# A change to a kernel

A Trainium2 kernel in raw Bass. Each change is traced through the code before it is run; then its result is given, and at the end why.

## The inputs

From the reference program:

~~~python
D_MODEL = 1024
BATCH = 1
SEQ = 256
DEPTH = 1
N_MIXERS = 3
CONF_CONV_WIDTH = 31
POOL_WINDOWS = (2, 4, 8, 16)
POOL_GROUPS = len(POOL_WINDOWS)
POOL_GROUP_DIM = D_MODEL // POOL_GROUPS
SHORT_CONV_WIDTH = 3
FFN_CONV_WIDTH = 3
D_FF = 2816
RMS_EPS = 1e-6
LN_EPS = 1e-5
N_A = (DEPTH + N_MIXERS - 1) // N_MIXERS
N_B = (DEPTH + N_MIXERS - 2) // N_MIXERS
N_C = (DEPTH + N_MIXERS - 3) // N_MIXERS
DEPTH_2 = 2
CHUNK = 64
N_MEM = 256
HEAD_DIM = 64
MIX_WIDTH = (D_MODEL * 3) // 4
N_MIX_HEADS = MIX_WIDTH // HEAD_DIM
MEM_WIDTH = D_MODEL - MIX_WIDTH
N_MEM_HEADS = MEM_WIDTH // HEAD_DIM
DECAY_LORA = 64
AAA_LORA = 64
GATE_LORA = 128
Q_BLOCK = 128
N_MIXERS_2 = 2
N_RWKV = (DEPTH_2 + 1) // 2
N_SB = DEPTH_2 // 2
ALPHA = (2 * DEPTH_2) ** 0.25
BETA = (8 * DEPTH_2) ** -0.25
LNX_EPS = 64e-5
RWKV_SHIFT = 3 * MIX_WIDTH + DECAY_LORA + AAA_LORA + GATE_LORA
RWKV_IN = RWKV_SHIFT + MEM_WIDTH
SB_IN = 3 * MIX_WIDTH + MEM_WIDTH
_drawn_inputs = setup_inputs
def setup_inputs(seed=0):
    out = dict(first_inputs(seed))
    for name, value in second_inputs(seed + 1).items():
        if name != "x":
            out[name + "_2"] = value
    return out
def setup_inputs(seed=0):
    import zlib
    import numpy as np
    out = dict(_drawn_inputs(seed))
    spreads = {}
    factors = {'norm_pre_mix': 3.3,
     'norm_post_mix': 3.123,
     'norm_post_ffn': 3.879,
     'a_pw1_b': 7.69,
     'a_dw_b': 4.049,
     'a_ln_g': 2.985,
     'a_ln_b': 8.0,
     'a_pw2_b': 5.195,
     'f_dw_b': 6.976,
     'rwkv_w_up_2': 8.0,
     'rwkv_k_k_2': 4.919,
     'rwkv_k_a_2': 2.982,
     'rwkv_lnx_g_2': 8.0,
     'rwkv_lnx_b_2': 8.0}
    for name, (base, spread) in spreads.items():
        noise = np.random.default_rng([zlib.crc32(name.encode()), seed]).standard_normal(out[name].shape)
        drawn = base * np.exp(spread * noise) if base else spread * noise
        out[name] = __import__('jax').numpy.asarray(drawn.astype(out[name].dtype))
    for name, factor in factors.items():
        out[name] = (out[name] * factor).astype(out[name].dtype)
    return out
~~~

## The kernel

This version passes the check below. Parts that the changes do not touch are left out, as marked.

~~~python
import math
from contextlib import ExitStack
import concourse.bass as bass
from concourse import mybir
F32 = mybir.dt.float32
F32R = mybir.dt.float32r
ALU = mybir.AluOpType
ACT = mybir.ActivationFunctionType
AX_X = mybir.AxisListType.X
P = 128
SEQ, D, DFF = 256, 1024, 2816
NT = SEQ // P
# ... lines 13 to 18 left out
C = 768
MT6 = C // P
HD = 64
NH, NMH = C // HD, 4
NMEM = 256
CHUNK = 64
ALPHA = 4.0 ** 0.25
DECAY = math.exp(-0.5)
RMS_EPS, LN_EPS, LNX_EPS = 1e-6, 1e-5, 64e-5
MOD_COLS = 256
MOD_SLOTS = 4
# ... lines 30 to 36 stand in the diff
        self.sem, self.total, self.count, self.todo = sem, 0, {}, []
    def events(self, names):
        assert not self.todo, self.todo
        self.todo = list(names)
        self.count = {n: self.total + i + 1 for i, n in enumerate(self.todo)}
        self.total += len(self.todo)
        assert len(self.count) == len(self.todo)
    def up(self, name):
        assert self.todo and self.todo[0] == name, (self.todo[:1], name)
        self.todo.pop(0)
        return self.sem
    def at(self, name):
        return self.count[name]
class Steps:
    def __init__(self, sem):
        self.sem, self.n = sem, 0
    def mark(self, ins):
        self.n += 1
        ins.then_inc(self.sem, 1)
        return self.n
    def step(self, eng, ins):
        self.mark(ins)
        eng.wait_ge(self.sem, self.n)
# ... lines 60 to 62 left out
        self.loaded, self.hi_done, self.lo_done, self.used = sems
# ... lines 64 to 72 left out
        for cols, view, src in self.chunks[g]:
            dst = self.raw[:, g % 2, cols[0]:cols[1]]
            sp.dma_start(dst.rearrange(view[0], **view[1]) if view else dst, src).then_inc(self.loaded[g % 2], 16)
    def split_hi(self, act, g):
        act.wait_ge(self.loaded[g % 2], self.load_no[g])
        if g >= 2:
            act.wait_ge(self.used, g - 1)
        act.activation(self.parts[:, g % 2, 0], self.raw[:, g % 2], ACT.Copy).then_inc(self.hi_done, 1)
    def split_lo(self, dve, g):
        dve.wait_ge(self.hi_done, g + 1)
        dve.tensor_tensor(self.parts[:, g % 2, 1], self.raw[:, g % 2], self.parts[:, g % 2, 0].bitcast(F32),
                          ALU.subtract).then_inc(self.lo_done, 1)
    def wait_split(self, pe, g):
        pe.wait_ge(self.lo_done, g + 1)
    def wait_used(self, eng, g):
        eng.wait_ge(self.used, g + 1)
    def part(self, g, which, lo, hi):
        return self.parts[:, g % 2, which, lo:hi]
def mm3(pe, out, lhs, rhs, start, stop):
    pe.matmul(out, lhs[0], rhs[0], start=start, stop=False)
    pe.matmul(out, lhs[0], rhs[1], start=False, stop=False)
    return pe.matmul(out, lhs[1], rhs[0], start=False, stop=stop)
# ... lines 95 to 106 left out
    first, at = {}, 0
    for name, n, _ in table:
# ... lines 109 to 111 left out
def weight_chunks(A):
    ring_a, ring_b, first = [], [], {}
# ... lines 114 to 135 left out
    wide = lambda n: [[(256 * c, 256 * c + 256)] for c in range(n)]
# ... lines 137 to 140 left out
    for i in range(2):
# ... lines 142 to 148 stand in the diff
        ffn(("ffn2", i), A["ffn2_w_gate_2"][i], A["ffn2_w_up_2"][i], A["ffn2_w_down_2"][i])
    return ring_a, ring_b, first
def build_program(nc, A, out):
    with ExitStack() as ctx:
# ... lines 153 to 162 left out
        actT = sb("actT", [P, 2, KD, SEQ], F32R)
# ... lines 164 to 169 left out
        ident = sb("ident", [P, P])
        head_ones = sb("head_ones", [P, P])
# ... lines 172 to 174 left out
        small = sb("small", [P, 112])
        _, first_col, n_params = param_table()
        par = sb("par", [P, n_params])
        arena_words = nc.sbuf_bytes_remaining // 4 - 16
        arena = sb("arena", [P, arena_words])
        ps = ctx.enter_context(nc.psum_tensor("ps", [P, 8, 512], F32))
# ... lines 181 to 193 left out
        def col(name, i=0):
            return par[:, first_col[name] + i:first_col[name] + i + 1]
# ... lines 196 to 201 left out
        ring_a = Ring(a_raw, a_parts, ([sem("a_loaded0"), sem("a_loaded1")], sem("a_hi_done"), sem("a_lo_done"),
                                       sem("a_used")), chunks_a)
        ring_b = Ring(b_raw, b_parts, ([sem("b_loaded0"), sem("b_loaded1")], sem("b_hi_done"), sem("b_lo_done"),
                                       sem("b_used")), chunks_b)
        dve_steps, act_steps, pool_steps = Steps(sem("dve_steps")), Steps(sem("act_steps")), Steps(sem("pool_steps"))
# ... lines 207 to 217 left out
        mem_pe, mem_act, mem_dve = signal("mem_pe"), signal("mem_act"), signal("mem_dve")
        norm_pe, norm_act, norm_dve = signal("norm_pe"), signal("norm_act"), signal("norm_dve")
        pe_out, pe_in = signal("pe_out"), signal("pe_in")
        act_out, dve_out = signal("act_out"), signal("dve_out")
# ... lines 222 to 254 left out
        def block_low(dve, i, t, yb):
# ... lines 256 to 258 left out
            dve.tensor_scalar(x_tok[:, t, HALF[0]], yb[:, t, HALF[0]], stats[:, t, 12:13], stats[:, t, 14:15],
                              ALU.subtract, ALU.mult).then_inc(low_ready[t], 1)
        def block_high(act, i, t, yb):
            act.wait_ge(shift_out[t], i)
            act.activation(x_tok[:, t, HALF[1]], yb[:, t, HALF[1]], ACT.Identity, bias=stats[:, t, 15:16],
                           scale=stats[:, t, 14:15]).then_inc(high_ready[t], 1)
        def turned_at(i, t, k):
# ... lines 266 to 271 stand in the diff
                for k in range(4 * h, 4 * h + 4):
                    ins = pe.transpose(turned_at(i, t, k), x_tok[:, t, k * P:(k + 1) * P], ident[:])
                ins.then_inc(token_turned[t], 1)
        def token_view(yb, t):
            return yb[:, t].rearrange("p (k n) -> p k n", k=KD)
        def tokens_act(act, i, t, yb, norm):
            act.wait_ge(token_turned[t], 2 * i + 1)
            w, src = slice(t * P, (t + 1) * P), turned_tok[:, t]
            if norm is not None:
                for k in range(4):
                    ins = act.activation(token_view(yb, t)[:, k], src[:, k], ACT.Identity, bias=col("ln_b", norm * KD + k),
                                         scale=col("ln_g", norm * KD + k))
# ... lines 284 to 868 left out
        def ffn_stage(name, conv, norm, hand, next_a, next_b, take):
# ... lines 870 to 882 left out
            BODY = NF // 2
# ... lines 884 to 895 left out
            with nc.Block() as block:
# ... lines 897 to 1029 left out
                def down_pe(pe, q, j, start, stop):
# ... lines 1031 to 1034 left out
                    ins.then_inc(ring_b.used, 1)
                @block.tensor
# ... lines 1037 to 1042 stand in the diff
                    with pe.Fori(1, BODY - 2) as j:
# ... lines 1044 to 1052 left out
                    tiles = [(q, j) for j in (BODY - 2, BODY - 1) for q in range(2)]
# ... lines 1054 to 1057 left out
                    for (t, n), tile in early + late:
                        if tile not in waited:
                            down_wait(pe, *tile)
                            waited.add(tile)
                        if (t, n) == BLOCKS[3] and tile == tiles[2] and not last:
                            turn_tokens(pe, hand, 0)
                        ins = down_block(pe, *tile, t, n, False, tile == tiles[-1])
                        if (t, n) == BLOCKS[3]:
# ... lines 1066 to 1071 stand in the diff
                        take[0](act)
# ... lines 1073 to 1213 left out
        FFN_SOURCES = {"ffn": ffn_views(A["f_up_w"][0][:, 0:DFF], A["f_up_w"][0][:, DFF:2 * DFF], A["f_down_w"][0])}
# ... lines 1215 to 1217 left out
        MEM_N = NMH * NT
        mem_scores = ps[:, 4:8, :].rearrange("p b (t m) -> p (b t) m", t=NT)
        mem_bank = lambda h: 2 * (h % 2) + h // 2
        neg_max, total, inv = (small[:, i * MEM_N:(i + 1) * MEM_N] for i in range(3))
# ... lines 1222 to 1225 left out
        def mem_scores_pe(pe, mqT):
            pe.wait_ge(mem_act.sem, mem_act.at("queries"))
            for h in range(NMH):
                r = slice((h % 2) * HD, (h % 2) * HD + HD)
                for t in range(NT):
                    ins = pe.matmul(mem_scores[:, 2 * mem_bank(h) + t], mqT[r, h // 2, t * P:(t + 1) * P],
                                    memkT[r, h // 2, :], start=True, stop=True)
            ins.then_inc(mem_pe.up("scores"), 1)
        def mem_turn_pe(pe, probs):
            pe.wait_ge(mem_dve.sem, mem_dve.at("probs"))
            for h in range(NMH):
                for m in range(2):
                    for t in range(NT):
                        ins = pe.transpose(turned[:, 2 * h + m, t * P:(t + 1) * P],
                                           probs[:, 2 * mem_bank(h) + t, m * P:(m + 1) * P], ident[:])
            ins.then_inc(mem_pe.up("probsT"), 1)
        def mem_out_pe(pe, probsT):
            pe.wait_ge(mem_act.sem, mem_act.at("probsT"))
            pe.wait_ge(mem_dve.sem, mem_dve.at("probsT"))
# ... lines 1245 to 1250 left out
        def mem_exp_act(act, probs):
            act.wait_ge(mem_dve.sem, mem_dve.at("max"))
            for i in range(MEM_N):
                ins = act.activation(probs[:, i], mem_scores[:, i], ACT.Exp, bias=neg_max[:, i:i + 1],
                                     accum_out=total[:, i:i + 1])
            ins.then_inc(mem_act.up("exp"), 1)
        def mem_probsT_act(act, probsT):
            act.wait_ge(mem_pe.sem, mem_pe.at("probsT"))
            act.activation(probsT[:, 0:4], turned[:, 0:4], ACT.Copy).then_inc(mem_act.up("probsT"), 1)
        def mem_hi_act(act):
            act.wait_ge(mem_pe.sem, mem_pe.at("out"))
            act.activation(actT[:, 0, 6:8], ps[:, 6:8, 0:SEQ], ACT.Copy).then_inc(mem_act.up("hi"), 1)
        def mem_max_dve(dve):
            dve.wait_ge(mem_pe.sem, mem_pe.at("scores"))
            dve.tensor_reduce(neg_max, mem_scores, AX_X, ALU.max, negate=True).then_inc(mem_dve.up("max"), 1)
        def mem_probs_dve(dve, probs):
            dve.wait_ge(mem_act.sem, mem_act.at("exp"))
            dve_steps.step(dve, dve.reciprocal(inv, total))
            dve.tensor_tensor(probs, probs, inv.unsqueeze(2).to_broadcast([P, MEM_N, NMEM]),
                              ALU.mult).then_inc(mem_dve.up("probs"), 1)
        def mem_probsT_dve(dve, probsT):
            dve.wait_ge(mem_pe.sem, mem_pe.at("probsT"))
            dve.tensor_copy(probsT[:, 4:8], turned[:, 4:8]).then_inc(mem_dve.up("probsT"), 1)
        def mem_lo_dve(dve):
            dve.wait_ge(mem_act.sem, mem_act.at("hi"))
            dve.tensor_tensor(actT[:, 1, 6:8], ps[:, 6:8, 0:SEQ],
                              actT[:, 0, 6:8].bitcast(F32), ALU.subtract).then_inc(mem_dve.up("lo"), 1)
        def output_stage(i, hand, got_norm):
# ... lines 1279 to 1285 left out
            with nc.Block() as block:
                @block.sync
                def _(sp):
                    for g in range(g0 + 2, g0 + 4 + 2):
                        ring_a.load(sp, g)
                        if g == g0 + 3:
                            load_row(sp, 0, norm_row("g", got_norm))
                            load_row(sp, 1, norm_row("b", got_norm))
                @block.scalar
                def _(act):
                    for c in range(2, 5):
                        act.wait_ge(ring_a.loaded[(g0 + c) % 2], ring_a.load_no[g0 + c])
                        if c > 2:
                            act.wait_ge(ring_a.used, g0 + (2 if c == 3 else 1))
                        act.activation(parts_of(c, 0), a_raw[:, (g0 + c) % 2], ACT.Copy).then_inc(ring_a.hi_done, 1)
                    norm_act_side(act, hand, yb, 1.0, norm)
# ... lines 1302 to 1317 left out
                def _(pe):
                    for c in range(2):
# ... lines 1320 to 1323 left out
                        ins.then_inc(ring_a.used, 1)
                    ring_a.wait_split(pe, g0 + 2)
                    for t, n in BLOCKS[:3]:
                        down_chunk(pe, parts_of, 2, t, n)
                    ring_a.wait_split(pe, g0 + 3)
                    for t, n in BLOCKS[:3]:
                        down_chunk(pe, parts_of, 3, t, n).then_inc(acc_done, 1)
# ... lines 1331 to 1336 stand in the diff
                w = [parts_of(c, s)[:, (k % 2) * D + n * 512:(k % 2) * D + n * 512 + 512] for s in range(2)]
                ins = mm3(pe, acc[t][:, HALF[n]], [actT[:, s, k, t * P:(t + 1) * P] for s in range(2)], w,
                          k == 0, k == KD - 1)
            return ins
        def rwkv_stages(take):
            z, mqT, lora, g_up, SIG, CUM, Av, KK, BON = carve(
                (20, SEQ), (2, SEQ), (C,), (C,), (MT6, SEQ), (MT6, SEQ), (MT6, SEQ), (MT6, SEQ), (MT6, SEQ))
# ... lines 1344 to 1376 stand in the diff
                @block.gpsimd
                def _(pool):
                    def select(view, base, cm, pattern):
# ... lines 1380 to 1385 stand in the diff
                        view = level_mask[l].rearrange("p (B h w) -> p B h w", h=2, w=b)[:, :, 1]
                        pool_steps.step(pool, pool.memset(view, 1.0))
# ... lines 1388 to 1398 left out
                    for h in range(2):
                        r = slice(h * HD, (h + 1) * HD)
# ... lines 1401 to 1581 stand in the diff
                      used):
# ... lines 1583 to 1658 left out
            with nc.Block() as block:
                @block.tensor
                def _(pe):
# ... lines 1662 to 1674 left out
                    def squares(p, b, lhs, rhs):
                        for mm in range(H6):
                            for c in range(2):
                                ins = pe.matmul(bank(b)[half[c], mm], lhs[half[c], p, mm], rhs[half[c], p, mm],
                                                start=True, stop=True)
# ... lines 1680 to 1685 stand in the diff
                                pe.wait_ge(dve_out.sem, dve_out.at((("S", 1), 0)))
# ... lines 1687 to 1751 left out
                                pe.wait_ge(dve_out.sem, dve_out.at((("S", 0), T) if c else (("S", 1), T - 1)))
# ... lines 1753 to 1792 left out
                def _(act):
                    def square(T):
                        act.wait_ge(dve_out.sem, dve_out.at(("cen", T)))
                        act.activation(SQ.rearrange("p a b c -> p (a b c)"), O.rearrange("p m a d -> p (m a d)"),
                                       ACT.Square).then_inc(act_out.up(("sq", T)), 1)
# ... lines 1798 to 1801 left out
                    def affine_out(T, two, ms):
                        act.wait_ge(pe_out.sem, pe_out.at(("nt", T)))
                        for m in ms:
                            ins = act.activation(V[:, m, T * P:(T + 1) * P], two[:, m * P:(m + 1) * P], ACT.Identity,
# ... lines 1806 to 1811 stand in the diff
                        for i in range(2):
                            act.wait_ge(pe_out.sem, pe_out.at(("tr", T, i)))
                            two = ps[:, 2 * i:2 * i + 2, :].rearrange("p b n -> p (b n)")
                            act.activation(tok[i], two[:, 0:C], ACT.Copy).then_inc(act_out.up(("tok", T, i)), 1)
                        for p in range(2):
# ... lines 1817 to 1819 left out
                            act.activation(LT[:, p], bank(p), ACT.Copy).then_inc(act_out.up(("LT", T, p)), 1)
# ... lines 1821 to 1871 left out
                def _(dve):
                    wide = lambda s: s.unsqueeze(2).to_broadcast([P, NH, HD])
                    def norm_sum(T):
                        dve.wait_ge(dve_out.sem, dve_out.at(("O", T, 1)))
                        dve.tensor_reduce(hs[0], Oh, AX_X, ALU.add).then_inc(dve_out.up(("sum", T)), 1)
                        dve.wait_ge(dve_out.sem, dve_out.at(("sum", T)))
                        dve.tensor_scalar(hs[0], hs[0], 1.0 / HD, None, ALU.mult).then_inc(dve_out.up(("mean", T)), 1)
                    def norm_centre(T):
                        dve.wait_ge(dve_out.sem, dve_out.at(("mean", T)))
                        dve.tensor_tensor(Oh, Oh, wide(hs[0]), ALU.subtract).then_inc(dve_out.up(("cen", T)), 1)
# ... lines 1882 to 1885 left out
                    def norm_scale(T):
                        dve.wait_ge(act_out.sem, act_out.at(("std", T)))
# ... lines 1888 to 1893 stand in the diff
                            dve.wait_ge(pe_out.sem, pe_out.at(("tr", T, i)))
                            two = ps[:, 2 * i:2 * i + 2, :].rearrange("p b n -> p (b n)")
                            dve.tensor_copy(tok[i], two[:, 0:C]).then_inc(dve_out.up(("tok", T, i)), 1)
# ... lines 1897 to 1939 left out
                                dve.wait_ge(pe_out.sem, pe_out.at((("S", c), T)))
# ... lines 1941 to 1967 left out
        def stick_stages(take):
# ... lines 1969 to 1980 left out
            with nc.Block() as block:
                @block.sync
                def _(sp):
                    for g in range(g0 + 2, g0 + 10 + 2):
                        ring_a.load(sp, g)
                @block.gpsimd
                def _(pool):
# ... lines 1988 to 1993 left out
                    pool_steps.step(pool, pool.affine_select(out=not_before, in_=not_before, compare_op=ALU.is_ge,
                                                             fill=0.0, base=0, pattern=[[1, P]], channel_multiplier=-1))
# ... lines 1996 to 2001 stand in the diff
                        ring_a.wait_split(pe, g)
                        i = c - 1
                        if i >= 4:
                            pe.wait_ge(act_steps.sem, act_at[c - 4])
                        for n in range(2):
                            for k in order:
                                if c == 0 and n == 0:
                                    wait_tokens(pe, k, got)
# ... lines 2010 to 2083 left out
                            pe.wait_ge(dve_out.sem, dve_out.at(("lo", m - 2)))
                        elif m == 1:
                            pe.wait_ge(mem_dve.sem, mem_dve.at("lo"))
# ... lines 2087 to 2139 left out
                    dve.wait_ge(dve_out.sem, dve_out.at("last"))
# ... lines 2141 to 2186 left out
            def _(sp):
                sp.wait_ge(out_stored, 16 * 2 * NT)
# ... lines 2189 to 2216 left out
~~~

## The check

Each version is built for the chip and then run in the instruction-level simulator with its race detector on. The run must end, and the outputs must be finite and agree with the reference within bounds. A version can fail by a data race, a semaphore race, a deadlock, NaN or inf, wrong values, a read of memory that it has not written, or a refusal by the build. The simulator fills memory that was never written with NaN and refuses most reads of bytes that still belong to an earlier tile.

## Change 1, to the kernel above

~~~diff
--- before.py
+++ after.py
@@ -30,7 +30,8 @@
 MOD_ORDER = [0, 4, 1, 5, 2, 6, 3, 7, 12, 16, 13, 17, 14, 18, 15, 19, 8, 9, 10, 11, 20, 21, 22, 23]
 QUAD = 32
 SHIFT_LEN = SEQ + TAPS - SHIFTS
-RWKV_ORDER = [3, 4, 5, 9, 0, 1, 2, 6, 7, 8]
+RWKV_CHUNKS = [[(2304, 2432)], [(2432, 2560)]] + [[(256 * i, 256 * i + 256)] for i in (3, 4, 5, 10, 0, 1, 2, 6, 7, 8)]
+RWKV_TILES = [[18], [19], [6, 7], [8, 9], [10, 11], [], [0, 1], [2, 3], [4, 5], [12, 13], [14, 15], [16, 17]]
 ACH, BCH = 2048, 1024
 class Signal:
     def __init__(self, sem):
@@ -142,7 +143,7 @@
         ffn(("ffn1", i), A["ffn1_w_gate_2"][i], A["ffn1_w_up_2"][i], A["ffn1_w_down_2"][i])
         if i == 0:
             w = A["rwkv_w_in_2"][0]
-            up("rwkv_in", w, [[(2560, 2688)], [(2688, 2816)]] + [wide(10)[i] for i in RWKV_ORDER])
+            up("rwkv_in", w, RWKV_CHUNKS)
         else:
             up("sb_in", A["sb_w_in_2"][0], wide(10)[9:] + wide(10)[:9])
         rows2(("w_out", i), A["w_out_2"][i])
@@ -266,6 +267,9 @@
             if i and t == 0 and k >= 6:
                 return ps[:, 0, (k - 6) * P:(k - 5) * P]
             return turned_tok[:, t, k]
+        def keep_busy(pe, n):
+            for _ in range(n):
+                pe.matmul(ps[:, 1, 0:P], ident[:], ident[:], start=True, stop=True)
         def turn_tokens(pe, i, t):
             for h, ready in enumerate((low_ready[t], high_ready[t])):
                 pe.wait_ge(ready, i + 1)
@@ -1037,6 +1041,7 @@
                 def _(pe):
                     if take is not None:
                         turn_tokens(pe, got, 1)
+                        keep_busy(pe, 7)
                     up_pe(pe, 0, 0)
                     up_pe(pe, 1, 0)
                     down_pe(pe, 0, 0, True, False)
@@ -1066,6 +1071,8 @@
                             ins.then_inc(ring_b.used, 1)
                         elif tile == tiles[-1]:
                             ins.then_inc(acc_done, 1)
+                    if not last:
+                        keep_busy(pe, 14)
                 @block.scalar
                 def _(act):
                     if take is not None:
@@ -1331,6 +1338,7 @@
                     down_chunk(pe, parts_of, 2, *BLOCKS[3]).then_inc(ring_a.used, 1)
                     turn_tokens(pe, hand, 0)
                     down_chunk(pe, parts_of, 3, *BLOCKS[3]).then_inc(ring_a.used, 1)
+                    keep_busy(pe, 14)
             return take_tokens(hand, yb, norm)
         def down_chunk(pe, parts_of, c, t, n):
             for k in range(2 * c, 2 * c + 2):
@@ -1344,33 +1352,45 @@
             R, K, V = (z[:, MT6 * i:MT6 * (i + 1)] for i in range(3))
             low, lowg = z[:, 18], z[:, 19]
             used = (20 + 2) * SEQ + 2 * C + 5 * MT6 * SEQ
+            reset_at = []
             reset = gate_m[:, C:D]
             mk = rows_all[:].rearrange("p a n -> p (a n)")[:, 0:16 * P].rearrange("p (m n) -> p m n", n=P)
             level_mask = [mk[:, l] for l in range(6)]
             pair_mask, below, upto = mk[:, 6], mk[:, 7], mk[:, 8]
             one_minus_mu, one_minus_ka = small[:, 24:44], small[:, 44:50]
+            norm_sum, norm_inv = small[:, 64:88], small[:, 88:112]
+            w_end = small[:, 0:24].rearrange("p (m c) -> p m c", m=MT6)
+            Winv, key = KK, V
+            wide = V.rearrange("p m t -> p (m t)").rearrange("p (t m d) -> p t m d", t=NT, m=MT6)
+            queries = 5
             g0 = sec["rwkv_in"]
             got = take[2]
-            z_tile = [2 * i + n for i in RWKV_ORDER for n in range(2)]
+            z_tile = [m for tiles in RWKV_TILES for m in tiles]
             act_out.events([("z", m) for m in z_tile])
             expect_memory()
-            mem_at = 22 * SEQ + 2 * C
-            probs, probsT = (arena[:, mem_at + i * 2048:mem_at + (i + 1) * 2048].rearrange("p (a b) -> p a b", a=8)
+            probs, probsT = (arena[:, used + i * 2048:used + (i + 1) * 2048].rearrange("p (a b) -> p a b", a=8)
                              for i in range(2))
             dve_out.events(["mu"] + [("z", m) for m in z_tile])
-            norm_act.events(["square", "kk", "root", "low", "decay", "rate"])
-            norm_pe.events(["sum", "decay", "rate"])
-            norm_dve.events(["sum", "kk", "cum", "cumx"])
+            norm_pe.events(["decay", "rate", "sum", "spread", "bonus"])
+            norm_act.events(["low", "decay", "lowg", "rate", "square", "root", "wide", "factor", "Wex", "Winv", "W"])
+            norm_dve.events(["cum", "sum", "cumx", "inv", "kk", "k", "q", "aw", "bb", "rk", "kb", "rw", "bon"])
             sum_of = [ps[:, 4 + m // 2, (m % 2) * SEQ:(m % 2 + 1) * SEQ] if m < 4 else ps[:, 2 + m, SEQ:2 * SEQ]
                       for m in range(MT6)]
-            load_at = 16 * 3
+            bonus = ps[:, 0:3, :].rearrange("p b (m t) -> p (b m) t", m=2)
             lora_loaded = sem("lora_loaded")
+            def chunk_bank(c):
+                return ps[:, c % 4, :].rearrange("p (n t) -> p n t", n=2)
+            def wait_read(eng, c):
+                if c == queries:
+                    eng.wait_ge(mem_act.sem, mem_act.at("queries"))
+                else:
+                    eng.wait_ge(dve_out.sem, dve_out.at(("z", RWKV_TILES[c][-1])))
             with nc.Block() as block:
                 @block.sync
                 def _(sp):
                     for g in range(g0 + 2, g0 + 12 + 2):
                         ring_a.load(sp, g)
-                        if g == g0 + 4:
+                        if g == g0 + 2:
                             sp.dma_start(lora[0:HD], A["rwkv_w_up_2"][0]).then_inc(lora_loaded, 16)
                             sp.dma_start(lora[HD:P], A["rwkv_a_up_2"][0]).then_inc(lora_loaded, 16)
                             sp.dma_start(g_up, A["rwkv_g_up_2"][0]).then_inc(lora_loaded, 16)
@@ -1380,6 +1400,9 @@
                         pool_steps.step(pool, pool.affine_select(out=view, in_=view, compare_op=ALU.is_ge, fill=0.0,
                                                                  base=base, pattern=pattern, channel_multiplier=cm))
                     take[4](pool)
+                    pool_steps.step(pool, pool.memset(reset, 1.0))
+                    pool_steps.step(pool, pool.memset(reset.rearrange("p (c w) -> p c w", w=CHUNK)[:, :, 0:1], 0.0))
+                    reset_at.append(pool_steps.n)
                     pool_steps.step(pool, pool.memset(mk[:, 0:9], 0.0))
                     for l in range(6):
                         b = 1 << l
@@ -1401,181 +1424,218 @@
                         if h:
                             pool_steps.step(pool, pool.tensor_copy(mk[r, 0:9, 0:HD], mk[r, 0:9, HD:P]))
                         pool_steps.step(pool, pool.tensor_copy(mk[r, 9, 0:HD], ident[r, r]))
-                    pool_steps.step(pool, pool.memset(reset, 1.0))
-                    pool_steps.step(pool, pool.memset(reset.rearrange("p (c w) -> p c w", w=CHUNK)[:, :, 0:1], 0.0))
-                masks_made = pool_steps.n
                 @block.tensor
                 def _(pe):
-                    turn_tokens(pe, got, 1)
-                    for c in range(12):
-                        g = g0 + c
+                    def project(c):
                         order = K_TURNED if c == 0 else range(KD)
-                        ring_a.wait_split(pe, g)
-                        if c >= 6:
-                            pe.wait_ge(dve_out.sem, dve_out.at(("z", z_tile[2 * (c - 6) + 1])))
+                        ring_a.wait_split(pe, g0 + c)
+                        if c >= 4:
+                            wait_read(pe, c - 4)
                         width = 256 if c >= 2 else P
-                        bank = (c - 2) % 4 if c >= 2 else 4 + c
                         for n in range(width // P):
                             for k in order:
-                                if c == 0 and n == 0:
+                                if c == 0:
                                     wait_tokens(pe, k, got)
-                                w = [ring_a.part(g, s, k * width + n * P, k * width + n * P + P) for s in range(2)]
-                                ins = mm3(pe, ps[:, bank, n * SEQ:(n + 1) * SEQ], w, [actT[:, s, k] for s in range(2)],
+                                w = [ring_a.part(g0 + c, s, k * width + n * P, k * width + n * P + P) for s in range(2)]
+                                ins = mm3(pe, chunk_bank(c)[:, n], w, [actT[:, s, k] for s in range(2)],
                                           k == order[0], k == order[-1])
                         ins.then_inc(ring_a.used, 1)
-                        if c == 2:
-                            mem_scores_pe(pe, mqT)
-                        elif c == 4:
-                            mem_turn_pe(pe, probs)
-                        elif c == 5:
-                            mem_out_pe(pe, probsT)
-                        elif c == 6:
-                            pe.wait_ge(norm_act.sem, norm_act.at("square"))
-                            for m in range(MT6):
-                                ins = pe.matmul(sum_of[m], head_ones[:], BON[:, m], start=True, stop=True)
-                            ins.then_inc(norm_pe.up("sum"), 1)
-                        elif c in (9, 10):
-                            r, name, before = ((slice(0, HD), "decay", "low"), (slice(HD, P), "rate", "decay"))[c - 9]
-                            pe.wait_ge(norm_act.sem, norm_act.at(before))
-                            if c == 9:
-                                pe.wait_ge(norm_dve.sem, norm_dve.at("sum"))
-                                pe.wait_ge(lora_loaded, 48)
-                            for m in range(MT6):
-                                ins = pe.matmul(sum_of[m], lora[r, m * P:(m + 1) * P], low[r], start=True, stop=True)
-                            ins.then_inc(norm_pe.up(name), 1)
+                    def low_rank(r, name):
+                        for m in range(MT6):
+                            ins = pe.matmul(sum_of[m], lora[r, m * P:(m + 1) * P], low[r], start=True, stop=True)
+                        ins.then_inc(norm_pe.up(name), 1)
+                    turn_tokens(pe, got, 1)
+                    keep_busy(pe, 7)
+                    project(0)
+                    project(1)
+                    project(2)
+                    pe.wait_ge(lora_loaded, 48)
+                    pe.wait_ge(norm_act.sem, norm_act.at("low"))
+                    low_rank(slice(0, HD), "decay")
+                    project(3)
+                    pe.wait_ge(norm_act.sem, norm_act.at("decay"))
+                    low_rank(slice(HD, P), "rate")
+                    project(4)
+                    project(5)
+                    pe.wait_ge(norm_act.sem, norm_act.at("square"))
+                    for t in range(NT):
+                        for m in range(MT6):
+                            at = t * NH + 2 * m
+                            ins = pe.matmul(ps[:, 4, at:at + 2], BON[:, m, t * P:(t + 1) * P], head_ones[:, 0:P:HD],
+                                            start=True, stop=True)
+                    ins.then_inc(norm_pe.up("sum"), 1)
+                    project(6)
+                    pe.wait_ge(norm_act.sem, norm_act.at("wide"))
+                    for m in range(MT6):
+                        for t in range(NT):
+                            ins = pe.matmul(sum_of[m][:, t * P:(t + 1) * P], wide[:, t, m], ident[:],
+                                            start=True, stop=True)
+                    ins.then_inc(norm_pe.up("spread"), 1)
+                    project(7)
+                    pe.wait_ge(norm_dve.sem, norm_dve.at("kk"))
+                    mem_scores_pe(pe, mqT)
+                    project(8)
+                    project(9)
+                    project(10)
+                    mem_turn_pe(pe, probs)
+                    project(11)
+                    pe.wait_ge(norm_dve.sem, norm_dve.at("rk"))
+                    wait_read(pe, 10)
+                    for m in range(MT6):
+                        ins = pe.matmul(bonus[:, m], head_ones[:], BON[:, m], start=True, stop=True)
+                    ins.then_inc(norm_pe.up("bonus"), 1)
+                    mem_out_pe(pe, probsT)
                 @block.scalar
                 def _(act):
+                    def take_out(c):
+                        ring_a.wait_used(act, g0 + c)
+                        if c == queries:
+                            act.activation(mqT, chunk_bank(c), ACT.Copy, scale=HD ** -0.5)\
+                               .then_inc(mem_act.up("queries"), 1)
+                        for n, m in enumerate(RWKV_TILES[c]):
+                            act.activation(z[:, m], chunk_bank(c)[:, n], ACT.Copy, scale=one_minus_mu[:, m:m + 1])\
+                               .then_inc(act_out.up(("z", m)), 1)
+                    def next_hi(c):
+                        ring_a.split_hi(act, g0 + c)
+                    def sigmoids(dst, name, bias):
+                        act.wait_ge(norm_pe.sem, norm_pe.at(name))
+                        for m in range(MT6):
+                            ins = act.activation(dst[:, m], sum_of[m], ACT.Sigmoid, bias=col(bias, m))
+                        ins.then_inc(norm_act.up(name), 1)
                     take[0](act)
+                    next_hi(1)
                     act.wait_ge(dve_out.sem, dve_out.at("mu"))
-                    for c in range(1, 13):
-                        if c < 12:
-                            ring_a.split_hi(act, g0 + c)
-                        if c == 4:
-                            mem_exp_act(act, probs)
-                        elif c == 6:
-                            mem_probsT_act(act, probsT)
-                        elif c == 8:
-                            act.wait_ge(norm_dve.sem, norm_dve.at("sum"))
-                            act.activation(BON, BON, ACT.Sqrt).then_inc(norm_act.up("root"), 1)
-                        if c >= 2:
-                            ring_a.wait_used(act, g0 + c - 1)
-                        if c == 2:
-                            act.activation(mqT, ps[:, 4:6, 0:SEQ], ACT.Copy, scale=HD ** -0.5)\
-                               .then_inc(mem_act.up("queries"), 1)
-                        for n in range(2 if c >= 3 else 0):
-                            m = z_tile[2 * (c - 3) + n]
-                            act.activation(z[:, m], ps[:, (c - 3) % 4, n * SEQ:(n + 1) * SEQ],
-                                           ACT.Copy, scale=one_minus_mu[:, m:m + 1]).then_inc(act_out.up(("z", m)), 1)
-                        if c == 5:
-                            act.wait_ge(dve_out.sem, dve_out.at(("z", 2 * MT6 - 1)))
-                            for m in range(MT6):
-                                ins = act.activation(BON[:, m], K[:, m], ACT.Square, scale=col("k_k", m))
-                            ins.then_inc(norm_act.up("square"), 1)
-                        elif c == 6:
-                            for m in range(MT6):
-                                ins = act.activation(KK[:, m], K[:, m], ACT.Copy, scale=col("k_k", m))
-                            ins.then_inc(norm_act.up("kk"), 1)
-                        elif c == 8:
-                            act.wait_ge(dve_out.sem, dve_out.at(("z", 18)))
-                            act.activation(low[0:HD], low[0:HD], ACT.Tanh).then_inc(norm_act.up("low"), 1)
-                        elif c in (10, 12):
-                            dst, name, bias = ((SIG, "decay", "w0"), (Av, "rate", "a0"))[(c - 10) // 2]
-                            act.wait_ge(norm_pe.sem, norm_pe.at(name))
-                            for m in range(MT6):
-                                ins = act.activation(dst[:, m], sum_of[m], ACT.Sigmoid, bias=col(bias, m))
-                            ins.then_inc(norm_act.up(name), 1)
+                    take_out(0)
+                    next_hi(2)
+                    act.wait_ge(dve_out.sem, dve_out.at(("z", 18)))
+                    act.activation(low[0:HD], low[0:HD], ACT.Tanh).then_inc(norm_act.up("low"), 1)
+                    take_out(1)
+                    next_hi(3)
+                    take_out(2)
+                    next_hi(4)
+                    sigmoids(SIG, "decay", "w0")
+                    act.wait_ge(dve_out.sem, dve_out.at(("z", 19)))
+                    act.activation(lowg, lowg, ACT.Sigmoid).then_inc(norm_act.up("lowg"), 1)
+                    take_out(3)
+                    next_hi(5)
+                    sigmoids(Av, "rate", "a0")
+                    take_out(4)
+                    next_hi(6)
+                    act.wait_ge(dve_out.sem, dve_out.at(("z", 11)))
+                    for m in range(MT6):
+                        ins = act.activation(BON[:, m], K[:, m], ACT.Square, scale=col("k_k", m))
+                    ins.then_inc(norm_act.up("square"), 1)
+                    take_out(queries)
+                    next_hi(7)
+                    act.wait_ge(norm_dve.sem, norm_dve.at("sum"))
+                    act.activation(norm_sum, norm_sum, ACT.Sqrt).then_inc(norm_act.up("root"), 1)
+                    act.wait_ge(norm_dve.sem, norm_dve.at("inv"))
+                    act.activation(wide.rearrange("p t m (h d) -> p (t m h) d", h=2),
+                                   norm_inv.unsqueeze(2).to_broadcast([P, NT * NH, HD]), ACT.Copy)\
+                       .then_inc(norm_act.up("wide"), 1)
+                    act.wait_ge(norm_act.sem, norm_act.at("rate"))
+                    for m in range(MT6):
+                        ins = act.activation(BON[:, m], Av[:, m], ACT.Identity, bias=one_minus_ka[:, m:m + 1],
+                                             scale=col("k_a", m))
+                    ins.then_inc(norm_act.up("factor"), 1)
+                    take_out(6)
+                    next_hi(8)
+                    act.wait_ge(norm_dve.sem, norm_dve.at("cumx"))
+                    act.activation(SIG, SIG, ACT.Exp, scale=-DECAY).then_inc(norm_act.up("Wex"), 1)
+                    act.activation(Winv, CUM, ACT.Exp, scale=DECAY).then_inc(norm_act.up("Winv"), 1)
+                    act.wait_ge(norm_act.sem, norm_act.at("Winv"))
+                    act.activation(CUM, CUM, ACT.Exp, scale=-DECAY).then_inc(norm_act.up("W"), 1)
+                    take_out(7)
+                    next_hi(9)
+                    take_out(8)
+                    next_hi(10)
+                    mem_exp_act(act, probs)
+                    act.wait_ge(norm_dve.sem, norm_dve.at("bb"))
+                    take_out(9)
+                    next_hi(11)
+                    take_out(10)
+                    mem_probsT_act(act, probsT)
+                    take_out(11)
                 @block.vector
                 def _(dve):
+                    def mix(c):
+                        for n, m in enumerate(RWKV_TILES[c]):
+                            dve.wait_ge(act_out.sem, act_out.at(("z", RWKV_TILES[c][-1])))
+                            src = chunk_bank(c)[:, n, 0:SEQ - 1]
+                            dve.scalar_tensor_tensor(z[:, m, 1:SEQ], src, col("mu", m), z[:, m, 1:SEQ],
+                                                     ALU.mult, ALU.add).then_inc(dve_out.up(("z", m)), 1)
+                    def next_lo(c):
+                        ring_a.split_lo(dve, g0 + c)
                     take[1](dve)
                     dve_steps.mark(dve.tensor_scalar(one_minus_ka, cols("k_a", MT6), -1.0, 1.0, ALU.mult, ALU.add))
                     dve.tensor_scalar(one_minus_mu, cols("mu", 20), -1.0, 1.0, ALU.mult, ALU.add)\
                         .then_inc(dve_out.up("mu"), 1)
-                    for c in range(1, 13):
-                        if c == 5:
-                            mem_probs_dve(dve, probs)
-                        if c < 12:
-                            ring_a.split_lo(dve, g0 + c)
-                        if c == 4:
-                            mem_max_dve(dve)
-                        elif c == 6:
-                            mem_probsT_dve(dve, probsT)
-                        elif c == 7:
-                            dve.wait_ge(norm_pe.sem, norm_pe.at("sum"))
-                            dve_steps.mark(dve.tensor_scalar(BON[:, 0:4], ps[:, 4:6, :].rearrange(
-                                "p b (m t) -> p (b m) t", m=2), 1e-24, None, ALU.max))
-                            dve.tensor_scalar(BON[:, 4:6], ps[:, 6:8, SEQ:2 * SEQ], 1e-24, None, ALU.max)\
-                               .then_inc(norm_dve.up("sum"), 1)
-                        for n in range(2 if c >= 3 else 0):
-                            m = z_tile[2 * (c - 3) + n]
-                            dve.wait_ge(act_out.sem, act_out.at(("z", m | 1)))
-                            src = ps[:, (c - 3) % 4, n * SEQ:(n + 1) * SEQ - 1]
-                            dve.scalar_tensor_tensor(z[:, m, 1:SEQ], src, col("mu", m), z[:, m, 1:SEQ],
-                                                     ALU.mult, ALU.add).then_inc(dve_out.up(("z", m)), 1)
-                        if c == 8:
-                            dve.wait_ge(norm_act.sem, norm_act.at("root"))
-                        for m in {8: [0], 9: [1], 10: [2], 11: [3], 12: [4, 5]}.get(c, []):
-                            dve_steps.step(dve, dve.reciprocal(BON[:, m], BON[:, m]))
-                            ins = dve.tensor_tensor(KK[:, m], KK[:, m], BON[:, m], ALU.mult)
-                            if m == MT6 - 1:
-                                ins.then_inc(norm_dve.up("kk"), 1)
-                        if c == 12:
-                            dve.wait_ge(norm_act.sem, norm_act.at("decay"))
-                            dve.wait_ge(pool_steps.sem, masks_made)
-                            for m in range(MT6):
-                                ins = dve.tensor_tensor_scan(CUM[:, m], reset, SIG[:, m], 0.0, ALU.mult, ALU.add)
-                            ins.then_inc(norm_dve.up("cum"), 1)
-                            dve.wait_ge(norm_dve.sem, norm_dve.at("cum"))
-                            dve.tensor_tensor(SIG, CUM, SIG, ALU.subtract).then_inc(norm_dve.up("cumx"), 1)
-            bonus = ps[:, 3:6, :].rearrange("p b (m t) -> p (b m) t", m=2)
-            w_end = small[:, 0:24].rearrange("p (m c) -> p m c", m=MT6)
-            pe_out.events(["bonus"])
-            act_out.events(["Wex", "Winv", "W"])
-            dve_out.events(["factor", "k", "b", "q", "rk", "bon", "kb"])
-            with nc.Block() as block:
-                @block.tensor
-                def _(pe):
-                    pe.wait_ge(dve_out.sem, dve_out.at("rk"))
+                    next_lo(1)
+                    mix(0)
+                    next_lo(2)
+                    mix(1)
+                    next_lo(3)
+                    mix(2)
+                    next_lo(4)
+                    mix(3)
+                    dve.wait_ge(pool_steps.sem, reset_at[0])
+                    dve.wait_ge(norm_act.sem, norm_act.at("decay"))
+                    for m in range(3):
+                        dve.tensor_tensor_scan(CUM[:, m], reset, SIG[:, m], 0.0, ALU.mult, ALU.add)
+                    next_lo(5)
+                    mix(4)
+                    next_lo(6)
+                    for m in range(3, MT6):
+                        ins = dve.tensor_tensor_scan(CUM[:, m], reset, SIG[:, m], 0.0, ALU.mult, ALU.add)
+                    ins.then_inc(norm_dve.up("cum"), 1)
+                    dve.wait_ge(norm_pe.sem, norm_pe.at("sum"))
+                    dve.tensor_scalar(norm_sum, ps[:, 4, 0:NT * NH], 1e-24, None, ALU.max)\
+                       .then_inc(norm_dve.up("sum"), 1)
+                    dve.wait_ge(norm_dve.sem, norm_dve.at("cum"))
+                    dve.tensor_tensor(SIG, CUM, SIG, ALU.subtract).then_inc(norm_dve.up("cumx"), 1)
+                    dve.wait_ge(norm_act.sem, norm_act.at("root"))
+                    dve.reciprocal(norm_inv, norm_sum).then_inc(norm_dve.up("inv"), 1)
+                    next_lo(7)
+                    mix(6)
+                    next_lo(8)
+                    dve.wait_ge(norm_pe.sem, norm_pe.at("spread"))
                     for m in range(MT6):
-                        ins = pe.matmul(bonus[:, m], head_ones[:], BON[:, m], start=True, stop=True)
-                    ins.then_inc(pe_out.up("bonus"), 1)
-                @block.scalar
-                def _(act):
-                    act.wait_ge(norm_dve.sem, norm_dve.at("cumx"))
-                    act.activation(SIG, SIG, ACT.Exp, scale=-DECAY).then_inc(act_out.up("Wex"), 1)
-                    mem_hi_act(act)
-                    act_steps.step(act, act.activation(lowg, lowg, ACT.Sigmoid))
-                    act.wait_ge(dve_out.sem, dve_out.at("q"))
-                    act.activation(KK, CUM, ACT.Exp, scale=DECAY).then_inc(act_out.up("Winv"), 1)
-                    act.wait_ge(act_out.sem, act_out.at("Winv"))
-                    act.activation(CUM, CUM, ACT.Exp, scale=-DECAY).then_inc(act_out.up("W"), 1)
-                @block.vector
-                def _(dve):
-                    dve.wait_ge(norm_act.sem, norm_act.at("rate"))
+                        ins = dve.scalar_tensor_tensor(key[:, m], K[:, m], col("k_k", m), sum_of[m], ALU.mult, ALU.mult)
+                    ins.then_inc(norm_dve.up("kk"), 1)
+                    dve.wait_ge(norm_act.sem, norm_act.at("factor"))
                     dve.wait_ge(norm_dve.sem, norm_dve.at("kk"))
-                    for m in range(MT6):
-                        ins = dve.tensor_scalar(BON[:, m], Av[:, m], col("k_a", m), one_minus_ka[:, m:m + 1],
-                                                ALU.mult, ALU.add)
-                    ins.then_inc(dve_out.up("factor"), 1)
-                    dve.wait_ge(dve_out.sem, dve_out.at("factor"))
-                    dve.tensor_tensor(K, K, BON, ALU.mult).then_inc(dve_out.up("k"), 1)
-                    dve.scalar_tensor_tensor(Av, KK, -1.0, Av, ALU.mult, ALU.mult).then_inc(dve_out.up("b"), 1)
-                    dve.wait_ge(act_out.sem, act_out.at("Wex"))
-                    dve.tensor_tensor(SIG, SIG, KK, ALU.mult).then_inc(dve_out.up("q"), 1)
-                    dve.wait_ge(dve_out.sem, dve_out.at("k"))
+                    dve.tensor_tensor(K, K, BON, ALU.mult).then_inc(norm_dve.up("k"), 1)
+                    mix(7)
+                    dve.wait_ge(norm_act.sem, norm_act.at("Wex"))
+                    dve.tensor_tensor(SIG, SIG, key, ALU.mult).then_inc(norm_dve.up("q"), 1)
+                    next_lo(9)
+                    mem_max_dve(dve)
+                    mix(8)
+                    dve.wait_ge(norm_act.sem, norm_act.at("Winv"))
+                    dve.tensor_tensor(Av, Av, Winv, ALU.mult).then_inc(norm_dve.up("aw"), 1)
+                    next_lo(10)
+                    dve.wait_ge(norm_dve.sem, norm_dve.at("aw"))
+                    dve.scalar_tensor_tensor(Av, key, -1.0, Av, ALU.mult, ALU.mult).then_inc(norm_dve.up("bb"), 1)
+                    mix(9)
+                    mem_probs_dve(dve, probs)
+                    next_lo(11)
+                    mix(10)
+                    mem_probsT_dve(dve, probsT)
+                    dve.wait_ge(norm_dve.sem, norm_dve.at("k"))
+                    dve.wait_ge(dve_out.sem, dve_out.at(("z", 5)))
                     for m in range(MT6):
                         ins = dve.scalar_tensor_tensor(BON[:, m], R[:, m], col("r_k", m), K[:, m], ALU.mult, ALU.mult)
-                    ins.then_inc(dve_out.up("rk"), 1)
-                    mem_lo_dve(dve)
-                    dve.wait_ge(act_out.sem, act_out.at("Winv"))
-                    dve.wait_ge(dve_out.sem, dve_out.at("b"))
-                    dve_steps.step(dve, dve.tensor_tensor(Av, Av, KK, ALU.mult))
-                    dve.wait_ge(pe_out.sem, pe_out.at("bonus"))
-                    dve.tensor_tensor(BON, bonus, V, ALU.mult).then_inc(dve_out.up("bon"), 1)
-                    dve.tensor_tensor(K, K, KK, ALU.mult).then_inc(dve_out.up("kb"), 1)
-                    dve.wait_ge(act_out.sem, act_out.at("W"))
-                    dve_steps.step(dve, dve.tensor_tensor(R, R, CUM, ALU.mult))
+                    ins.then_inc(norm_dve.up("rk"), 1)
+                    dve.wait_ge(norm_dve.sem, norm_dve.at("rk"))
+                    dve.tensor_tensor(K, K, Winv, ALU.mult).then_inc(norm_dve.up("kb"), 1)
+                    dve.wait_ge(norm_act.sem, norm_act.at("W"))
+                    dve.tensor_tensor(R, R, CUM, ALU.mult).then_inc(norm_dve.up("rw"), 1)
+                    mix(11)
                     dve_steps.step(dve, dve.tensor_copy(w_end, CUM.rearrange("p m (c w) -> p m c w", w=CHUNK)
                                                         [:, :, :, CHUNK - 1]))
+                    dve.wait_ge(norm_pe.sem, norm_pe.at("bonus"))
+                    dve.wait_ge(dve_out.sem, dve_out.at(("z", 17)))
+                    dve.tensor_tensor(BON, bonus, V, ALU.mult).then_inc(norm_dve.up("bon"), 1)
             pairs = [mk[:, i, 0:HD] for i in range(10)]
             rwkv_core(R, K, V, SIG, Av, BON, CUM, KK, lowg, g_up, w_end, pairs[0:6], *pairs[6:10], used)
         def rwkv_core(R, K, V, Q, BB, BON, CUM, KK, lowg, g_up, w_end, level_mask, pair_mask, below, upto, ident2,
@@ -1680,6 +1740,8 @@
                         return ins
                     for T in range(NT):
                         for i, src in enumerate((V, Q, K, BB)):
+                            if T == 0 and i == 3:
+                                pe.wait_ge(mem_dve.sem, mem_dve.at("lo"))
                             if T and i == 0:
                                 pe.wait_ge(act_out.sem, act_out.at((("RS", 1), 0, 1)))
                             if T and i == 1:
@@ -1806,6 +1868,7 @@
                                                  bias=col("lnx_b", m), scale=col("lnx_g", m))
                         if MT6 - 1 in ms:
                             ins.then_inc(act_out.up(("ln", T)), 1)
+                    mem_hi_act(act)
                     for c in range(2):
                         ring_a.split_hi(act, sec["w_out", 0] + c)
                     for T in range(NT):
@@ -1888,6 +1951,7 @@
                         dve.reciprocal(hs[3], hs[2]).then_inc(dve_out.up(("inv", T)), 1)
                         dve.wait_ge(dve_out.sem, dve_out.at(("inv", T)))
                         dve.tensor_tensor(Oh, Oh, wide(hs[3]), ALU.mult).then_inc(dve_out.up(("normal", T)), 1)
+                    mem_lo_dve(dve)
                     dve.memset(O[0:CHUNK], 0.0).then_inc(dve_out.up("zero"), 1)
                     for T in range(NT):
                         for i in range(2, 4):
@@ -1996,6 +2060,7 @@
                 @block.tensor
                 def _(pe):
                     turn_tokens(pe, got, 1)
+                    keep_busy(pe, 7)
                     for c in range(10):
                         g = g0 + c
                         order = K_TURNED if c == 0 else range(KD)
~~~

### Trace

1. The hunks in order.
 - Constants: `RWKV_CHUNKS` and `RWKV_TILES` replace `RWKV_ORDER`; the weight table uses the new list.
 - `keep_busy` is new: plain matmuls into `ps[:, 1, 0:P]`. It is called in the FFN (start and end), at the end of the output stage, and at the start of the rwkv and stick stages.
 - rwkv setup: `probs`/`probsT` move to `arena[used:]`, the norm event lists change, `wide` and `key` alias V, `Winv` aliases KK, `small[64:112]` is used.
 - The lora load moves up to g0+2; the `reset` memsets move up and record `reset_at`.
 - PE, ACT and DVE programs are rewritten, and the separate bonus block is merged in.
 - Core: `mem_hi_act` and `mem_lo_dve` move in, with a PE wait on "lo" at T=0, i=3.

2. Columns. Are the weights still matched to the tiles? z tile m covers columns 128m. Tile 18 is 2304..2432 and tile 19 is 2432..2560, the first two chunks. Chunk 5 is i=10, columns 2560..2816, the queries, and `RWKV_TILES[5]` is empty. Chunks 2 to 4 are i=3,4,5, tiles 6 to 11 (K); 6 to 8 are R; 9 to 11 are V, tiles 12 to 17. Twelve chunks remain, widths 128,128,256..., matching `width = 256 if c >= 2 else P`.

3. Event order: `up` asserts it.
 - `norm_pe`: decay, rate, sum, spread, bonus, as PE issues them.
 - `norm_act`: low, decay, lowg, rate, square, root, wide, factor, Wex, Winv, W, as ACT issues them.
 - `norm_dve`: cum, sum, cumx, inv, kk, k, q, aw, bb, rk, kb, rw, bon, as DVE issues them.
 - z on both engines: 18,19,6..11,0..5,12..17. The lists empty.
 - mem "hi" and "lo" are raised in the core, still after "probsT".

4. Chunk banks. `chunk_bank(c)` is bank c%4, and `project(c)` for c>=4 waits for c-4. c=4 waits for z18; c=9 waits for c=5, the "queries" event; c=11 waits for z11's successor chunk 7, tile 3. `mix(c)` waits for the last ACT copy of its chunk, so ACT and DVE do not meet in a bank, and DVE's increment implies ACT has read.

5. Banks 4 to 7. `low_rank` decay, then rate after "decay" (the sigmoids have read). "sum" writes bank 4 columns 0..23 after "square", which ACT issues after the rate sigmoids. Spread follows "wide", which follows "inv" and DVE's read of bank 4. `mem_scores_pe` follows "kk", the last reader of spread. `mem_out_pe` waits for both probsT copies before writing banks 6,7. Each overwrite has its wait.

6. Bonus now covers banks 0,1,2. The last chunks there are 8, 9 and 10. `wait_read(pe, 10)` waits for z15, after mixes 8 and 9 in DVE order. Chunk 11 is in bank 3, so ACT's `take_out(11)` does not touch it. Closed.

7. V as scratch. Could `take_out(9)` overwrite `key` too early? ACT first does `act.wait_ge(norm_dve.sem, norm_dve.at("bb"))`, and bb is the last reader of `key`. The writes of `wide` are read by PE, and DVE's kk waits for "spread". `wide` has 2·6·128=1536 words, the size of V; index t·12+2m+h matches both the sum's `at` and the broadcast of `norm_inv`. The spread matmul gives wideᵀ, channels by tokens, which `sum_of[m]` needs.

8. In-place chains.
 - SIG: scan waits for "decay" and `reset_at[0]`, cumx waits for cum, Wex for cumx, q for Wex.
 - CUM: Winv reads it, W waits for Winv.
 - Av: factor reads it before aw, since DVE waited for "factor"; bb waits for aw.
 - BON: square, read by PE; factor follows "root", hence after that read; K·BON; rk waits for k; PE reads; bon waits for "bonus".
 - R: rk, then kb's wait for rk, then rw waits for W. K is multiplied by Winv only after rk.
 - The algebra equals the removed block: BB = −kk·a·Winv, Q = Wex·kk.

9. small. `w_end` is `small[0:24]`, the words of `neg_max`, `total`, `inv` (8 each). They end with `mem_probs_dve`; "probsT" from PE, awaited in `mem_probsT_dve`, follows "probs". `norm_inv` ends at 112, the width. `one_minus_ka` is now read by ACT: it is written before "mu", on which ACT waits, and the Trainium skill calls the Vector queue strict FIFO.

10. Deadlock? The tight cycle: PE spread needs wide, ACT; wide needs inv, DVE; inv needs root, ACT, after `next_hi(7)`, which needs chunk 5 used, which is before spread on PE. Next, `project(9)` needs `next_lo(9)`, behind q, behind Wex, behind `next_hi(8)` needing chunk 6 used: earlier on PE. ACT's wait for "bb" needs `next_lo(10)`, whose `next_hi(10)` precedes `mem_exp_act`. `mem_turn_pe` needs probs, behind `mix(9)`, behind `take_out(9)`, needing chunk 9 used. Bonus needs rk, before `mix(11)`. No cycle.

11. Moved memory tail. `mem_hi_act` reads banks 6,7 in the core; PE's i=3 transposes take banks 6,7 after the wait for "lo", and i=0..2 take 0..5. "lo" waits for "hi", first on its queue. `probs` and `probsT` at word 14848 to 18944 lie past `used`, so BON and the rest are not overlapped. Core reuses that space only in its own later block.

12. `keep_busy` and bank 1. Could another engine be reading bank 1? The skill's PSUM page makes any two-engine access to one bank and quadrant a collision. `turned_at` puts two tiles in bank 0 columns 0..255; the bases of `turned_tok` and `acc` are in left-out lines. Nothing printed puts a reader in bank 1 there. Chunk 0 now starts in bank 0 after the first `wait_tokens`, whose body is left out as well; bank 0 holds only t=0 tiles, while the matmul's moving operand spans both t. The operands are legal and `ident` is already used by the preceding transposes.

13. Early lora load. It goes to arena words 5632 on, issued after chunk g0+2's load, perhaps during `take`. Whether `yb` lies there is left out; no conflict is printed.

14. Forecast: the printed orders close. The riskiest new access is `keep_busy` in bank 1 beside token and accumulator readers, with chunk 0 in bank 0 next; the visible line for the latter is `wait_tokens(pe, k, got)`. If something fails, a data race there is likeliest; a pass is expected.

Verdict before the run: it passes the check (chance of passing: 75 in 100).

### Result

The version passed the check. It also gave the right result on a Trainium2 chip.

## Why change 1 passed

A near version failed with a data race:

~~~text
PsumBankConflict: PSUM bank conflict (core 0): DVE READ(ps) and the earlier PE WRITE(ps) both use PSUM bank 6, partitions 0-31, and nothing orders them: the earlier instruction is PE instruction #4426 and engine DVE is only synchronized with PE instructions through #4424.
Prior Instruction I-4897 :  PE Matmult out=[dt.float32@ps_set+3072:[[4096, 64], [1, 256]]] in=[dt.float32@arena_set+17152:[[20306, 128], [1, 256]], dt.float32@memv_set+256:[[512, 128], [1, 64]]] start_tensor_calc=False stop_tensor_calc=True tile_size=(128, 64) tile_position=(0, 0) 
[cut]
~~~

From that version to this one:

~~~diff
--- before.py
+++ after.py
@@ -1377,4 +1377,5 @@
             sum_of = [ps[:, 4 + m // 2, (m % 2) * SEQ:(m % 2 + 1) * SEQ] if m < 4 else ps[:, 2 + m, SEQ:2 * SEQ]
                       for m in range(MT6)]
+            bonus = ps[:, 0:3, :].rearrange("p b (m t) -> p (b m) t", m=2)
             lora_loaded = sem("lora_loaded")
             def chunk_bank(c):
@@ -1480,8 +1481,7 @@
                     project(11)
                     pe.wait_ge(norm_dve.sem, norm_dve.at("rk"))
-                    pe.wait_ge(mem_act.sem, mem_act.at("probsT"))
-                    pe.wait_ge(mem_dve.sem, mem_dve.at("probsT"))
+                    wait_read(pe, 10)
                     for m in range(MT6):
-                        ins = pe.matmul(sum_of[m], head_ones[:], BON[:, m], start=True, stop=True)
+                        ins = pe.matmul(bonus[:, m], head_ones[:], BON[:, m], start=True, stop=True)
                     ins.then_inc(norm_pe.up("bonus"), 1)
                     mem_out_pe(pe, probsT)
@@ -1636,8 +1636,5 @@
                     dve.wait_ge(norm_pe.sem, norm_pe.at("bonus"))
                     dve.wait_ge(dve_out.sem, dve_out.at(("z", 17)))
-                    four = ps[:, 4:6, :].rearrange("p b (m t) -> p (b m) t", m=2)
-                    dve_steps.mark(dve.tensor_tensor(BON[:, 0:4], four, V[:, 0:4], ALU.mult))
-                    dve.tensor_tensor(BON[:, 4:6], ps[:, 6:8, SEQ:2 * SEQ], V[:, 4:6], ALU.mult)\
-                       .then_inc(norm_dve.up("bon"), 1)
+                    dve.tensor_tensor(BON, bonus, V, ALU.mult).then_inc(norm_dve.up("bon"), 1)
             pairs = [mk[:, i, 0:HD] for i in range(10)]
             rwkv_core(R, K, V, SIG, Av, BON, CUM, KK, lowg, g_up, w_end, pairs[0:6], *pairs[6:10], used)
~~~

The place most easily broken is the end of the new PE program: the bonus matmuls, then at once `mem_out_pe(pe, probsT)`, while DVE still has `dve.tensor_tensor(BON, bonus, V, ALU.mult)` to do. `mem_hi_act` shows memory output in banks 6 and 7. In the near version bonus used `sum_of`, whose tiles 4 and 5 are columns 256 to 511 of those same banks. DVE waited for "bonus" and for its own z17, and neither covers PE's writes after the bonus matmuls. The waits inside `mem_out_pe` cover the probsT copies, and DVE issues its copy before the bonus read, so they do not cover that read.

The message names the pair: a DVE read, and PE #4426 writing `ps_set+3072`, which is 6·512, bank 6; DVE is synchronized with PE only through #4424. That #4424 is the last bonus matmul is likely.

The rule is in the message and on the PSUM page: a bank and quadrant, not an address, must be ordered. Here `bonus = ps[:, 0:3, :]` moves the read to banks 0 to 2. Chunks 8, 9 and 10 last used those, and `wait_read(pe, 10)` waits for z15, after DVE's mixes 8 and 9, each of which follows its ACT copies. Chunk 11 is in bank 3. So the later PE writes in banks 6 and 7 no longer meet that read.

The trace in hindsight. Step 6 decided this place: it cleared banks 0 to 2 of earlier readers. It did not set the DVE read of bonus beside the later writes of `mem_out_pe`, which step 5 puts in banks 6 and 7; the two together close it, but no step joined them.

Step 4 is false in "z11's successor chunk 7": z0 of chunk 6 follows z11; chunk 7 holds tiles 2 and 3, and the wait is for z3.

Steps 12 and 13 rested on left-out lines: the bases of `turned_tok` and `acc`, the body of `wait_tokens`, and the place of `yb`. Step 11's "only in its own later block" rested on left-out core code. The pass settles these for the simulator; the separate chip run gave the right result. Step 14 ranked `keep_busy` riskiest; the near version broke at bonus.

To carry over. When a PE result is moved to other PSUM banks and further matmuls follow without waiting for its reader, check the reader's banks against the following writes by bank and quadrant, as well as checking earlier readers before the result is written.
